# A change to a kernel

A Trainium2 kernel in Tile. Each change is traced through the code before it is run; then its result is given, and at the end why.

## The inputs

From the reference program:

~~~python
D_MODEL = 2048
BATCH = 1
SEQ = 256
DEPTH = 2
N_MIXERS = 4
HEAD_DIM = 128
N_SB_HEADS = D_MODEL // HEAD_DIM
N_FOX_HEADS = D_MODEL // HEAD_DIM
SWA_HEAD_DIM = 64
N_SWA_HEADS = D_MODEL // SWA_HEAD_DIM
N_SWA_KV_HEADS = N_SWA_HEADS // 8
WINDOW = 128
MLA_HEADS = D_MODEL // 128
Q_LORA = D_MODEL // 4
KV_LORA = D_MODEL // 8
QK_NOPE = 128
QK_ROPE = 64
V_HEAD = 128
ROPE_THETA = 10000.0
MEM_LEN = 256
MEM_HEADS = 4
MEM_HEAD_DIM = 128
D_FF = ((8 * D_MODEL // 3 + 255) // 256) * 256
CONV_WIDTH = 3
NUM_BUCKETS = 32
MAX_DISTANCE = 128
Q_BLOCK = 128
EPS = 1e-6
SB_W = N_SB_HEADS * HEAD_DIM
FOX_W = N_FOX_HEADS * HEAD_DIM
SWA_W = N_SWA_HEADS * SWA_HEAD_DIM
SWA_KV_W = N_SWA_KV_HEADS * SWA_HEAD_DIM
MLA_W = MLA_HEADS * V_HEAD
MEM_W = MEM_HEADS * MEM_HEAD_DIM
kernel_name = 'hybrid_interleaved_sb_fox_swa_mla'
~~~

The reference program's inputs, by name, type and shape:

~~~text
x: float32 [1, 256, 2048]
mem: float32 [1, 256, 2048]
positions: int32 [1, 256]
rel_bias: float32 [32, 32]
attn_norm: float32 [2, 2048]
mem_norm: float32 [2, 2048]
w_mem_kv: float32 [2, 2048, 1024]
ffn_norm: float32 [2, 2048]
ffn_w_up: float32 [2, 2048, 11264]
ffn_conv_w: float32 [2, 3, 11264]
ffn_conv_b: float32 [2, 11264]
ffn_w_down: float32 [2, 5632, 2048]
final_norm: float32 [2048]
sb_w_in: float32 [1, 2048, 6656]
sb_w_out: float32 [1, 2560, 2048]
fox_w_in: float32 [1, 2048, 6672]
fox_b_f: float32 [1, 16]
fox_w_out: float32 [1, 2560, 2048]
swa_w_in: float32 [0, 2048, 3072]
swa_sinks: float32 [0, 32]
swa_w_out: float32 [0, 2560, 2048]
mla_w_in: float32 [0, 2048, 1344]
mla_q_norm: float32 [0, 512]
mla_w_uq: float32 [0, 512, 3072]
mla_kv_norm: float32 [0, 256]
mla_w_ukv: float32 [0, 256, 4096]
mla_w_out: float32 [0, 2560, 2048]
~~~

## The kernel

This version passes the check below.

~~~python
from contextlib import ExitStack
import concourse.bass as bass
import concourse.tile as tile
from concourse import mybir
from concourse._compat import with_exitstack
from concourse.masks import make_identity
F32 = mybir.dt.float32
F32R = mybir.dt.float32r
BF16 = mybir.dt.bfloat16
AF = mybir.ActivationFunctionType
ALU = mybir.AluOpType
AX = mybir.AxisListType
P = 128
T = 256
HD = 128
MH = 4
EPS = 1e-6
SCALE = HD ** -0.5
NEG = -1e30
CW = 1024
def thirds(nf):
    a = (nf + 2) // 3
    b = (nf - a + 1) // 2
    return [a, b, nf - a - b]
class Trunk:
    def __init__(self, ctx, tc, a, out):
        self.tc, self.nc, self.a, self.out = tc, tc.nc, a, out
        self.KT = a["xT"].shape[1]
        self.NH = a["wq0"].shape[0]
        self.NF = a["wg0"].shape[0]
        pool = lambda n, b, **k: ctx.enter_context(tc.tile_pool(name=n, bufs=b, **k))
        self.cp = pool("const", 1)
        self.rawp = pool("raw", 5)
        self.whp = pool("wh", 3)
        self.wlp = pool("wl", 3)
        self.actp = pool("act", MH + max(self.NH, self.KT))
        self.vp = pool("v", 2)
        self.qkp = pool("qk", 2)
        self.tmp = pool("tmp", 8)
        self.smp = pool("soft", 3)
        self.sm = pool("small", 2)
        self.rp = pool("rp", 2)
        self.ps = pool("acc", 4, space=bass.MemoryType.PSUM)
        self.pm = pool("misc", 4, space=bass.MemoryType.PSUM)
        self.n = 0
    def nm(self, s):
        self.n += 1
        return f"{s}_{self.n}"
    def T_(self, n=384, dt=F32):
        return self.tmp.tile([P, 384], dt, tag="tmp", name=self.nm("t"))[:, :n]
    def bank(self, pool):
        tag = "acc" if pool is self.ps else "misc"
        return pool.tile([P, 512], F32, tag=tag, name=self.nm("ps"))
    def act_slot(self):
        return self.actp.tile([P, 2 * T], F32R, tag="act", name=self.nm("act"))
    def consts(self):
        nc, cp, a = self.nc, self.cp, self.a
        KT, NH = self.KT, self.NH
        def load(name, shape):
            t = cp.tile(shape, F32, tag=name, name=name)
            nc.scalar.dma_start(t, a[name])
            return t
        self.gains = load("gains", [P, 7, KT])
        self.cw = load("convw", [P, 2, 3, 2 * self.NF])
        self.cb = load("convb", [P, 2, 2 * self.NF])
        self.bf = load("bf", [P, NH])
        self.ident = cp.tile([P, P], F32, tag="ident", name="ident")
        make_identity(nc, self.ident)
        self.ones = cp.tile([P, P], F32, tag="ones", name="ones")
        nc.gpsimd.memset(self.ones, 1.0)
        self.mhalf = cp.tile([P, 2], F32, tag="mhalf", name="mhalf")
        nc.gpsimd.memset(self.mhalf, -0.5)
        self.identb = cp.tile([P, P], BF16, tag="identb", name="identb")
        nc.vector.tensor_copy(self.identb, self.ident)
        def tri(name, dt, op, inside, outside, cm, pat, base=0):
            t = self.T_(P)
            nc.gpsimd.memset(t, inside)
            nc.gpsimd.affine_select(out=t, in_=t, compare_op=op, fill=outside, base=base,
                                    pattern=[[pat, P]], channel_multiplier=cm)
            r = cp.tile([P, P], dt, tag=name, name=name)
            nc.vector.tensor_copy(r, t)
            return r
        self.negL = tri("negL", F32R, ALU.is_ge, -1.0, 0.0, 1, -1)
        self.mstrict = tri("mstrict", BF16, ALU.is_gt, 0.0, NEG, -1, 1)
        self.mcausal = tri("mcausal", BF16, ALU.is_ge, 0.0, NEG, 1, -1)
        self.U = tri("U", F32, ALU.is_ge, 1.0, 0.0, -1, 1)
        self.negones = cp.tile([P, P], F32R, tag="negones", name="negones")
        nc.vector.tensor_scalar(out=self.negones, in0=self.ones, scalar1=-1.0, scalar2=None, op0=ALU.mult)
        self.keep = cp.tile([P, 3, P], F32, tag="keep", name="keep")
        nc.gpsimd.memset(self.keep, 1.0)
        for b in (0, 2):
            nc.gpsimd.affine_select(out=self.keep[:, b, :], in_=self.keep[:, b, :], compare_op=ALU.is_gt,
                                    fill=0.0, base=0, pattern=[[1, P]], channel_multiplier=-1)
        self.sel = cp.tile([P, NH], BF16, tag="sel", name="sel")
        nc.gpsimd.memset(self.sel, 0.0)
        for b in (0, 32, 64):
            nc.gpsimd.affine_select(out=self.sel, in_=self.sel, compare_op=ALU.not_equal, fill=1.0,
                                    base=-b, pattern=[[-1, NH]], channel_multiplier=1)
    def stream(self, src):
        nc = self.nc
        n = src.shape[-1]
        raw = self.rawp.tile([P, CW], F32, tag="raw", name=self.nm("raw"))[:, :n]
        nc.sync.dma_start(raw, src)
        wh = self.whp.tile([P, CW], F32R, tag="wh", name=self.nm("wh"))[:, :n]
        wl = self.wlp.tile([P, CW], F32R, tag="wl", name=self.nm("wl"))[:, :n]
        nc.scalar.copy(wh, raw)
        nc.vector.tensor_tensor(out=wl, in0=raw, in1=wh.bitcast(F32), op=ALU.subtract)
        return wh, wl
    def mm(self, out, l, r, start=False, stop=False, **k):
        self.nc.tensor.matmul(out, l, r, start=start, stop=stop, **k)
    def mm3(self, out, lh, ll, rh, rl, start, stop, **k):
        self.mm(out, lh, rh, start, False, **k)
        self.mm(out, lh, rl, False, False, **k)
        self.mm(out, ll, rh, False, stop, **k)
    def colmm(self, ps, w, c0, acts, start, stop):
        wh, wl = w
        for i, x in enumerate(acts):
            s = slice((c0 + i) * P, (c0 + i + 1) * P)
            self.mm3(ps[:, :T], wh[:, s], wl[:, s], x[:, :T], x[:, T:],
                     start and i == 0, stop and i == len(acts) - 1)
    def col_job(self, src, acts):
        ps = self.bank(self.ps)
        per = CW // P
        for c in range(0, len(acts), per):
            part = acts[c:c + per]
            w = self.stream(src[:, c * P:(c + len(part)) * P])
            self.colmm(ps, w, 0, part, c == 0, c + per >= len(acts))
        return ps
    def row_job(self, src, acts):
        pss = [self.bank(self.ps) for _ in range(2)]
        for c in range(src.shape[0]):
            wh, wl = self.stream(src[c])
            for i in range(2):
                x = acts[2 * c + i]
                s = slice(i * 512, (i + 1) * 512)
                first = c == 0 and i == 0
                last = c == src.shape[0] - 1 and i == 1
                for b in range(2):
                    self.mm3(pss[b], x[:, b * P:(b + 1) * P], x[:, T + b * P:T + (b + 1) * P],
                             wh[:, s], wl[:, s], first, last)
        return pss
    def split(self, dst_h, dst_l, src):
        self.nc.scalar.copy(dst_h, src)
        self.nc.vector.tensor_tensor(out=dst_l, in0=src, in1=dst_h.bitcast(F32), op=ALU.subtract)
    def gain_split(self, dst, x, g):
        nc = self.nc
        nc.scalar.activation(dst[:, :T], x, AF.Copy, scale=g)
        nc.vector.scalar_tensor_tensor(out=dst[:, T:], in0=x, scalar=g, in1=dst[:, :T].bitcast(F32),
                                       op0=ALU.mult, op1=ALU.subtract)
    def add_square(self, ssq, x, first, pool=False):
        nc = self.nc
        sq = ssq if first else self.T_(T)
        if pool:
            nc.gpsimd.tensor_tensor(out=sq, in0=x, in1=x, op=ALU.mult)
        else:
            nc.scalar.activation(sq, x, AF.Square)
        if not first:
            eng = nc.gpsimd if pool else nc.vector
            eng.tensor_tensor(out=ssq, in0=ssq, in1=sq, op=ALU.add)
    def new_ssq(self):
        return self.rp.tile([P, T], F32, tag="ssq", name=self.nm("ssq"), bufs=1)
    def rnorm(self, ssq):
        nc = self.nc
        ps = self.bank(self.pm)
        for b in range(2):
            self.mm(ps[:, b:b + 1], ssq[:, b * P:(b + 1) * P], self.ones[:, 0:1], b == 0, b == 1,
                    skip_group_check=True)
        ms = self.sm.tile([P, 2], F32, tag="ms", name=self.nm("ms"))
        nc.vector.tensor_scalar(out=ms, in0=ps[:, 0:2], scalar1=1.0 / (self.KT * P), scalar2=EPS,
                                op0=ALU.mult, op1=ALU.add)
        rcol = self.sm.tile([P, 2], F32, tag="rcol", name=self.nm("rcol"))
        nc.gpsimd.tensor_tensor(out=rcol, in0=ms, in1=self.mhalf, op=ALU.pow)
        dg = self.T_(T)
        for b in range(2):
            nc.vector.tensor_scalar(out=dg[:, b * P:(b + 1) * P], in0=self.ident, scalar1=rcol[:, b:b + 1],
                                    scalar2=None, op0=ALU.mult)
        ps2 = self.bank(self.pm)
        self.mm(ps2[:, :T], self.ones, dg, True, True)
        rB = self.rp.tile([P, T], F32, tag="rB", name=self.nm("rB"))
        nc.scalar.copy(rB, ps2[:, :T])
        return rcol, rB
    def scaled_split(self, dst, ps, rB):
        t = self.T_(T)
        self.nc.vector.tensor_tensor(out=t, in0=ps[:, :T], in1=rB, op=ALU.mult)
        self.split(dst[:, :T], dst[:, T:], t)
    def row_split(self, dst, pss, rcol):
        nc = self.nc
        for b in range(2):
            s = rcol[:, b:b + 1]
            nc.scalar.activation(dst[:, b, 0], pss[b], AF.Copy, scale=s)
            nc.vector.scalar_tensor_tensor(out=dst[:, b, 1], in0=pss[b], scalar=s, in1=dst[:, b, 0].bitcast(F32),
                                           op0=ALU.mult, op1=ALU.subtract)
    def tri_values(self, v, hs, a_h, a_l):
        ps = self.bank(self.pm)
        self.mm3(ps[:, :T], v[:, 0, 0, hs], v[:, 0, 1, hs], a_h[:, :T], a_l[:, :T], True, True)
        self.mm3(ps[:, P:T], v[:, 1, 0, hs], v[:, 1, 1, hs], a_h[:, T:], a_l[:, T:], False, True,
                 skip_group_check=True)
        o = self.act_slot()
        self.split(o[:, :T], o[:, T:], ps[:, :T])
        return o
    def sb_head(self, q, k, v, hs):
        nc = self.nc
        z = self.bank(self.pm)
        self.mm3(z[:, :T], k[:, :P], k[:, T:T + P], q[:, :T], q[:, T:], True, True)
        self.mm3(z[:, T:384], k[:, P:T], k[:, T + P:], q[:, P:T], q[:, T + P:], False, True,
                 skip_group_check=True)
        zz = z[:, :384]
        e = self.T_()
        nc.scalar.activation(e, zz, AF.Abs)
        nc.scalar.activation(e, e, AF.Exp, scale=-1.0)
        nc.scalar.activation(e, e, AF.Ln, bias=1.0)
        sp = self.T_()
        nc.vector.scalar_tensor_tensor(out=sp, in0=zz, scalar=0.0, in1=e, op0=ALU.max, op1=ALU.add)
        nc.vector.tensor_tensor(out=sp, in0=sp, in1=self.keep.rearrange("p a b -> p (a b)"), op=ALU.mult)
        sh, sl = self.T_(dt=F32R), self.T_(dt=F32R)
        self.split(sh, sl, sp)
        kw = dict(stop=True, skip_group_check=True)
        for s in (sh, sl):
            self.mm(z[:, :T], self.negL, s[:, :T], **kw)
            self.mm(z[:, P:T], self.negones, s[:, T:], **kw)
            self.mm(z[:, T:384], self.negL, s[:, T:], **kw)
        self.mm(z[:, :P], self.identb, self.mstrict, **kw)
        self.mm(z[:, T:384], self.identb, self.mstrict, **kw)
        w = self.T_()
        nc.scalar.activation(w, zz, AF.Exp)
        ah, al = self.T_(dt=F32R), self.T_(dt=F32R)
        self.split(ah, al, w)
        return self.tri_values(v, hs, ah, al)
    def softmax(self, ps, parts):
        nc = self.nc
        w = self.smp.tile([P, 512], F32, tag="sm", name=self.nm("sm"))
        nmx = self.sm.tile([P, 2], F32, tag="nmx", name=self.nm("nmx"))
        den = self.sm.tile([P, 2], F32, tag="den", name=self.nm("den"))
        for i, s in enumerate(parts):
            nc.vector.tensor_reduce(out=nmx[:, i:i + 1], in_=ps[:, s], axis=AX.X, op=ALU.max, negate=True)
            nc.scalar.activation(w[:, s], ps[:, s], AF.Exp, bias=nmx[:, i:i + 1], accum_out=den[:, i:i + 1])
        rec = self.sm.tile([P, 2], F32, tag="rec", name=self.nm("rec"))
        nc.vector.reciprocal(rec, den)
        for i, s in enumerate(parts):
            nc.vector.tensor_scalar(out=w[:, s], in0=w[:, s], scalar1=rec[:, i:i + 1], scalar2=None, op0=ALU.mult)
        return w
    def fox_gates(self, xg, rcol):
        nc = self.nc
        KT, NH = self.KT, self.NH
        n = KT * NH
        raw = self.rawp.tile([P, CW], F32, tag="raw", name="wfraw")[:, :n].rearrange("p (k h) -> p k h", h=NH)
        nc.sync.dma_start(raw, self.a["wf"])
        wf = self.whp.tile([P, CW], F32R, tag="wh", name="wf")[:, :2 * n].rearrange("p (k a h) -> p k a h", a=2, h=NH)
        nc.scalar.copy(wf[:, :, 0, :], raw)
        nc.vector.tensor_tensor(out=wf[:, :, 1, :], in0=raw, in1=wf[:, :, 0, :].bitcast(F32),
                                op=ALU.subtract)
        ps = self.bank(self.pm)
        W = 2 * NH
        for k in range(KT):
            for b in range(2):
                self.mm(ps[:, b * W:(b + 1) * W], xg[k][:, b * P:(b + 1) * P],
                        wf[:, k].rearrange("p a h -> p (a h)"), k == 0 and b == 0, False, skip_group_check=True)
                self.mm(ps[:, b * W:b * W + NH], xg[k][:, T + b * P:T + (b + 1) * P], wf[:, k, 0, :],
                        False, k == KT - 1 and b == 1, skip_group_check=True)
        pv = ps[:, :2 * W].rearrange("p (b a h) -> p b a h", b=2, a=2)
        low = self.sm.tile([P, 2, NH], F32, tag="flow", name="flow")
        nc.scalar.copy(low, pv[:, :, 1, :])
        f = self.sm.tile([P, 2, NH], F32, tag="f", name="f")
        nc.vector.tensor_tensor(out=f, in0=pv[:, :, 0, :], in1=low, op=ALU.add)
        for b in range(2):
            nc.vector.scalar_tensor_tensor(out=f[:, b], in0=f[:, b], scalar=rcol[:, b:b + 1], in1=self.bf,
                                           op0=ALU.mult, op1=ALU.add)
        e = self.sm.tile([P, 2, NH], F32, tag="fe", name="fe")
        nc.scalar.activation(e, f, AF.Abs)
        nc.scalar.activation(e, e, AF.Exp, scale=-1.0)
        nc.scalar.activation(e, e, AF.Ln, bias=1.0)
        nc.vector.scalar_tensor_tensor(out=low, in0=f, scalar=0.0, in1=f, op0=ALU.max, op1=ALU.subtract)
        nc.vector.tensor_tensor(out=e, in0=e, in1=low, op=ALU.add)
        spf = self.T_(T).rearrange("p (b r) -> p b r", b=2)
        nc.gpsimd.memset(spf, 0.0)
        for r in (0, 32, 64):
            nc.vector.tensor_copy(spf[:, :, r:r + NH], e)
        ps = self.bank(self.pm)
        self.mm(ps[:, :P], spf[:, 0], self.U, True, True)
        self.mm(ps[:, P:T], spf[:, 0], self.ones, False, False, skip_group_check=True)
        self.mm(ps[:, P:T], spf[:, 1], self.U, False, True, skip_group_check=True)
        c = self.T_(T)
        nc.scalar.copy(c, ps[:, :T])
        parts = [self.tmp.tile([P, 2 * 384], BF16, tag="tmp", name=f"cpart{i}")[:, :T] for i in range(2)]
        self.c3 = self.cp.tile([P, T], BF16, tag="c3", name="c3")
        rest = self.T_(T)
        nc.vector.tensor_copy(parts[0], c)
        nc.vector.tensor_tensor(out=rest, in0=c, in1=parts[0], op=ALU.subtract)
        nc.vector.tensor_copy(parts[1], rest)
        nc.vector.tensor_tensor(out=self.c3, in0=rest, in1=parts[1], op=ALU.subtract)
        nc.vector.tensor_copy(self.c3[0:32], parts[0][0:32])
        nc.vector.tensor_copy(self.c3[32:64], parts[1][32:64])
        self.n3 = self.cp.tile([P, T], BF16, tag="n3", name="n3")
        nc.vector.tensor_scalar(out=self.n3, in0=self.c3, scalar1=-1.0, scalar2=None, op0=ALU.mult)
    def fox_head(self, q, k, v, hs, h):
        nc = self.nc
        s = self.bank(self.pm)
        kw = dict(stop=True, skip_group_check=True)
        q0 = slice(0, P)
        self.mm3(s[:, :T], q[:, P:T], q[:, T + P:], k[:, :T], k[:, T:], True, True)
        self.mm3(s[:, T:384], q[:, :P], q[:, T:T + P], k[:, :P], k[:, T:T + P], False, **kw)
        c3, n3, sel = self.c3, self.n3, self.sel[:, h:h + 1].to_broadcast([P, P])
        for j in range(2):
            self.mm(s[:, j * P:(j + 1) * P], n3[:, P:T], sel, **kw)
        self.mm(s[:, T:384], n3[:, q0], sel, **kw)
        self.mm(s[:, :T], sel, c3, **kw)
        self.mm(s[:, T:384], sel, c3[:, q0], **kw)
        self.mm(s[:, P:T], self.identb, self.mcausal, **kw)
        self.mm(s[:, T:384], self.identb, self.mcausal, **kw)
        w = self.softmax(s, [slice(0, T), slice(T, 384)])
        pt = self.bank(self.pm)
        for dst, src in ((0, 2), (1, 0), (2, 1)):
            nc.tensor.transpose(pt[:, dst * P:(dst + 1) * P], w[:, src * P:(src + 1) * P], self.ident)
        ph, pl = self.T_(dt=F32R), self.T_(dt=F32R)
        self.split(ph, pl, pt[:, :384])
        return self.tri_values(v, hs, ph, pl)
    def mem_head(self, q, h):
        nc = self.nc
        s = self.bank(self.pm)
        k = self.memk[h]
        for b in range(2):
            self.mm3(s[:, b * T:(b + 1) * T], q[:, b * P:(b + 1) * P], q[:, T + b * P:T + (b + 1) * P],
                     k[:, :T], k[:, T:], b == 0, True, skip_group_check=b == 1)
        w = self.softmax(s, [slice(0, T), slice(T, 512)])
        pt = self.bank(self.pm)
        for m in range(2):
            for b in range(2):
                nc.tensor.transpose(pt[:, m * T + b * P:m * T + (b + 1) * P],
                                    w[:, b * T + m * P:b * T + (m + 1) * P], self.ident)
        ph = self.smp.tile([P, 512], F32R, tag="sm", name=self.nm("ph"))
        pl = self.smp.tile([P, 512], F32R, tag="sm", name=self.nm("pl"))
        self.split(ph, pl, pt)
        ps = self.bank(self.pm)
        hs = slice(h * HD, (h + 1) * HD)
        for m in range(2):
            self.mm3(ps[:, :T], self.memv[:, m, 0, hs], self.memv[:, m, 1, hs],
                     ph[:, m * T:(m + 1) * T], pl[:, m * T:(m + 1) * T], m == 0, m == 1)
        o = self.act_slot()
        self.split(o[:, :T], o[:, T:], ps[:, :T])
        return o
    def mem_kv(self, l):
        nc, a, KT = self.nc, self.a, self.KT
        xm = []
        ssq = None
        if l == 0:
            ssq = self.new_ssq()
        for k in range(KT):
            if k % 4 == 0:
                raw = self.rawp.tile([P, CW], F32, tag="raw", name=self.nm("raw"))
                nc.sync.dma_start(raw, a["memT"][:, k:k + 4, :].rearrange("p a t -> p (a t)"))
            src = raw[:, (k % 4) * T:(k % 4 + 1) * T]
            t = self.act_slot()
            self.gain_split(t, src, self.gains[:, 2 + l, k:k + 1])
            if l == 0:
                self.add_square(ssq, src, k == 0, pool=True)
            xm.append(t)
        if l == 0:
            rcol, rB = self.rnorm(ssq)
            self.mrcol = self.cp.tile([P, 2], F32, tag="mrcol", name="mrcol")
            self.mrB = self.cp.tile([P, T], F32, tag="mrB", name="mrB")
            nc.vector.tensor_copy(self.mrcol, rcol)
            nc.vector.tensor_copy(self.mrB, rB)
        self.memk = []
        for h in range(MH):
            ps = self.col_job(a[f"wmk{l}"][h], xm)
            t = self.cp.tile([P, 2 * T], F32R, tag=f"memk{h}", name=self.nm("memk"))
            self.scaled_split(t, ps, self.mrB)
            self.memk.append(t)
        pss = self.row_job(a[f"wmv{l}"], xm)
        self.memv = self.cp.tile([P, 2, 2, 512], F32R, tag="memv", name=self.nm("memv"))
        self.row_split(self.memv, pss, self.mrcol)
    def mixer(self, l, ssq):
        nc, a = self.nc, self.a
        xg = self.xg
        os_, om = [], []
        for g in range(self.NH // 4):
            pss = self.row_job(a[f"wv{l}"][g], xg)
            if g == 0:
                rcol, rB = self.rnorm(ssq)
                rBs = self.rp.tile([P, T], F32, tag="rBs", name=self.nm("rBs"), bufs=1)
                nc.vector.tensor_scalar(out=rBs, in0=rB, scalar1=SCALE, scalar2=None, op0=ALU.mult)
                if l == 1:
                    self.fox_gates(xg, rcol)
            v = self.vp.tile([P, 2, 2, 512], F32R, tag="v", name=self.nm("v"))
            self.row_split(v, pss, rcol)
            for i in range(4):
                h = 4 * g + i
                hs = slice(i * HD, (i + 1) * HD)
                q = self.qkp.tile([P, 2 * T], F32R, tag="q", name=self.nm("q"))
                k = self.qkp.tile([P, 2 * T], F32R, tag="k", name=self.nm("k"))
                self.scaled_split(q, self.col_job(a[f"wq{l}"][h], xg), rBs)
                self.scaled_split(k, self.col_job(a[f"wk{l}"][h], xg), rB)
                os_.append(self.sb_head(q, k, v, hs) if l == 0 else self.fox_head(q, k, v, hs, h))
            if g == 0:
                self.mem_kv(l)
            if g == min(1, self.NH // 4 - 1):
                for h in range(MH):
                    q = self.qkp.tile([P, 2 * T], F32R, tag="q", name=self.nm("q"))
                    self.scaled_split(q, self.col_job(a[f"wqm{l}"][h], xg), rBs)
                    om.append(self.mem_head(q, h))
        return os_, om
    def project(self, parts, done):
        nc = self.nc
        for n0 in range(0, self.KT, 4):
            pss = [self.bank(self.ps) for _ in range(4)]
            for i, (src, per, acts) in enumerate(parts):
                for j in range(0, 4, per):
                    w = self.stream(src(n0 + j))
                    for m in range(per):
                        self.colmm(pss[j + m], w, m * len(acts), acts, i == 0, i == len(parts) - 1)
                        if i == len(parts) - 1:
                            x = self.x[:, n0 + j + m]
                            nc.vector.tensor_tensor(out=x, in0=pss[j + m][:, :T], in1=x, op=ALU.add)
                            done(n0 + j + m)
    def next_norm(self, g):
        ssq = self.new_ssq()
        def done(n):
            self.gain_split(self.xg[n], self.x[:, n], self.gains[:, g, n:n + 1])
            self.add_square(ssq, self.x[:, n], n == 0)
        return ssq, done
    def final_norm(self):
        ssq = self.new_ssq()
        def done(n):
            self.add_square(ssq, self.x[:, n], n == 0)
        return ssq, done
    def ffn_conv(self, ps, rB, l, j):
        nc = self.nc
        u, c = self.T_(T), self.T_(T)
        nc.vector.tensor_tensor(out=u, in0=ps[:, :T], in1=rB, op=ALU.mult)
        w = lambda t: self.cw[:, l, t, j:j + 1]
        nc.scalar.activation(c, u, AF.Identity, scale=w(2), bias=self.cb[:, l, j:j + 1])
        nc.vector.scalar_tensor_tensor(out=c[:, 1:], in0=u[:, :T - 1], scalar=w(1), in1=c[:, 1:],
                                       op0=ALU.mult, op1=ALU.add)
        nc.vector.scalar_tensor_tensor(out=c[:, 2:], in0=u[:, :T - 2], scalar=w(0), in1=c[:, 2:],
                                       op0=ALU.mult, op1=ALU.add)
        return c
    def ffn_up(self, l, j, rn):
        nc, a = self.nc, self.a
        pg = self.col_job(a[f"wg{l}"][j], self.xg)
        if not rn:
            rn.append(self.rnorm(self.ffn_ssq)[1])
        rB = rn[0]
        s = self.ffn_conv(pg, rB, l, j)
        nc.scalar.activation(s, s, AF.Silu)
        pv = self.col_job(a[f"wu{l}"][j], self.xg)
        c = self.ffn_conv(pv, rB, l, self.NF + j)
        nc.vector.tensor_tensor(out=c, in0=c, in1=s, op=ALU.mult)
        h = self.act_slot()
        self.split(h[:, :T], h[:, T:], c)
        return h
    def ffn(self, l, done):
        a = self.a
        rn, hid = [], []
        lo = 0
        for t, n in enumerate(thirds(self.NF)):
            end = min(lo + n + 2, self.NF)
            while len(hid) < end:
                hid.append(self.ffn_up(l, len(hid), rn))
            acts = hid[lo:lo + n]
            c = min((n + 1) // 2, CW // P)
            src = a[f"wd{l}{t}"]
            self.project([(lambda m: src[m][:, :c * P], 1, acts[:c]),
                          (lambda m: src[m][:, c * P:], 1, acts[c:])],
                         done if t == 2 else (lambda m: None))
            lo += n
    def run(self):
        nc, a, KT = self.nc, self.a, self.KT
        self.x = self.cp.tile([P, KT, T], F32, tag="x", name="x")
        self.xgbuf = self.cp.tile([P, KT, 2 * T], F32R, tag="xg", name="xg")
        self.xg = [self.xgbuf[:, k] for k in range(KT)]
        self.consts()
        ssq = self.new_ssq()
        for k in range(0, KT, 4):
            nc.sync.dma_start(self.x[:, k:k + 4], a["xT"][:, k:k + 4])
        for k in range(KT):
            self.gain_split(self.xg[k], self.x[:, k], self.gains[:, 0, k:k + 1])
        for k in range(KT):
            self.add_square(ssq, self.x[:, k], k == 0, pool=True)
        half = min(8, self.NH)
        for l in range(2):
            os_, om = self.mixer(l, ssq)
            self.ffn_ssq, done = self.next_norm(4 + l)
            wo, wom = a[f"wo{l}"], a[f"wom{l}"]
            parts = [(lambda n: wo[n][:, :half * P], 1, os_[:half]),
                     (lambda n: wom[n // 2], 2, om)]
            if self.NH > half:
                parts.append((lambda n: wo[n][:, half * P:], 1, os_[half:]))
            self.project(parts, done)
            ssq, done = self.next_norm(1) if l == 0 else self.final_norm()
            self.ffn(l, done)
        _, rB = self.rnorm(ssq)
        for n0 in range(0, KT, 4):
            for n in range(n0, n0 + 4):
                nc.vector.scalar_tensor_tensor(out=self.x[:, n], in0=self.x[:, n], scalar=self.gains[:, 6, n:n + 1],
                                               in1=rB, op0=ALU.mult, op1=ALU.mult)
            nc.sync.dma_start(self.out[:, n0:n0 + 4], self.x[:, n0:n0 + 4])
@with_exitstack
def trunk_kernel(ctx, tc, arrays, out):
    Trunk(ctx, tc, arrays, out).run()
def pack(i):
    import numpy as np
    f = {k: np.asarray(v) for k, v in i.items()}
    D = f["x"].shape[-1]
    KT = D // P
    NH = D // HD
    FF = f["ffn_w_down"].shape[1]
    NF = FF // P
    MW = MH * HD
    def cols(w):
        K, N = w.shape
        return np.ascontiguousarray(w.reshape(K // P, P, N // P, P).transpose(2, 1, 0, 3)).reshape(N // P, P, K)
    def rows(w):
        K, N = w.shape
        t = w.reshape(K // (2 * P), 2, P, N // 512, 512).transpose(3, 0, 2, 1, 4)
        return np.ascontiguousarray(t).reshape(N // 512, K // (2 * P), P, 1024)
    def act(x):
        return np.ascontiguousarray(x[0].T.reshape(KT, P, T).transpose(1, 0, 2))
    def vec(g):
        return g.reshape(g.shape[:-1] + (-1, P))
    o = {"xT": act(f["x"]), "memT": act(f["mem"])}
    g = np.concatenate([f["attn_norm"], f["mem_norm"], f["ffn_norm"], f["final_norm"][None]])
    o["gains"] = np.ascontiguousarray(vec(g).transpose(2, 0, 1))
    o["convw"] = np.ascontiguousarray(vec(f["ffn_conv_w"]).transpose(3, 0, 1, 2))
    o["convb"] = np.ascontiguousarray(vec(f["ffn_conv_b"]).transpose(2, 0, 1))
    o["bf"] = np.ascontiguousarray(np.broadcast_to(f["fox_b_f"], (P, NH)))
    fox = f["fox_w_in"][0]
    o["wf"] = np.ascontiguousarray(fox[:, 3 * D:3 * D + NH].reshape(KT, P, NH).transpose(1, 0, 2))
    for l, (w, wo, qm) in enumerate(((f["sb_w_in"][0], f["sb_w_out"][0], 3 * D),
                                     (fox, f["fox_w_out"][0], 3 * D + NH))):
        o[f"wq{l}"] = cols(w[:, :D])
        o[f"wk{l}"] = cols(w[:, D:2 * D])
        o[f"wv{l}"] = rows(w[:, 2 * D:3 * D])
        o[f"wqm{l}"] = cols(w[:, qm:qm + MW])
        kv = f["w_mem_kv"][l]
        o[f"wmk{l}"] = cols(kv[:, :MW])
        o[f"wmv{l}"] = rows(kv[:, MW:])[0]
        o[f"wo{l}"] = cols(wo[:D])
        m = cols(wo[D:])
        o[f"wom{l}"] = np.ascontiguousarray(m.reshape(KT // 2, 2, P, MW).transpose(0, 2, 1, 3)).reshape(KT // 2, P, 2 * MW)
        up = f["ffn_w_up"][l]
        o[f"wg{l}"] = cols(up[:, :FF])
        o[f"wu{l}"] = cols(up[:, FF:])
        lo = 0
        for t, n in enumerate(thirds(NF)):
            o[f"wd{l}{t}"] = cols(f["ffn_w_down"][l][lo * P:(lo + n) * P])
            lo += n
    return o
def kernel(**inputs):
    import numpy as np
    import concourse.bacc as bacc
    from concourse.bass_utils import run_bass_kernel_spmd
    arrays = pack(inputs)
    nc = bacc.Bacc("TRN2", target_bir_lowering=False, num_devices=1)
    aps = {k: nc.dram_tensor(f"in_{k}", v.shape, mybir.dt.from_np(v.dtype), kind="ExternalInput").ap()
           for k, v in arrays.items()}
    shape = arrays["xT"].shape
    out = nc.dram_tensor("out_y", shape, F32, kind="ExternalOutput").ap()
    with tile.TileContext(nc) as tc:
        trunk_kernel(tc, aps, out)
    r = run_bass_kernel_spmd(nc, [{f"in_{k}": v for k, v in arrays.items()}], core_ids=[0])
    y = r.results[0]["out_y"]
    KT = shape[1]
    return np.ascontiguousarray(y.transpose(1, 0, 2).reshape(KT * P, T).T)[None]
~~~

## The check

Each version is built for the chip and then run in the instruction-level simulator with its race detector on. The run must end, and the outputs must be finite and agree with the reference within bounds. A version can fail by a data race, a semaphore race, a deadlock, NaN or inf, wrong values, a read of memory that it has not written, or a refusal by the build. The simulator fills memory that was never written with NaN and refuses most reads of bytes that still belong to an earlier tile. Tile gives a tile its slot at its first write; tiles of one tag take their slots in the order in which the code first writes them, while other ready work may be reordered; a deadlock over slots is found when the kernel is built.

## Change 1, to the kernel above

~~~diff
--- before.py
+++ after.py
@@ -43,6 +43,8 @@
         self.ps = pool("acc", 4, space=bass.MemoryType.PSUM)
         self.pm = pool("misc", 4, space=bass.MemoryType.PSUM)
         self.n = 0
+        self.last = None
+        self.bg = []
     def nm(self, s):
         self.n += 1
         return f"{s}_{self.n}"
@@ -106,8 +108,29 @@
         nc.scalar.copy(wh, raw)
         nc.vector.tensor_tensor(out=wl, in0=raw, in1=wh.bitcast(F32), op=ALU.subtract)
         return wh, wl
+    def pin(self, ins):
+        if self.last is not None:
+            self.tc.add_manual_dep(ins.ins, self.last,
+                                   mybir.DependencyInfo(mybir.DependencyClass.NoSync, mybir.DependencyReason.DATA),
+                                   reason="order")
+        self.last = ins.ins.name
     def mm(self, out, l, r, start=False, stop=False, **k):
-        self.nc.tensor.matmul(out, l, r, start=start, stop=stop, **k)
+        self.pin(self.nc.tensor.matmul(out, l, r, start=start, stop=stop, **k))
+    def transpose(self, out, x):
+        self.pin(self.nc.tensor.transpose(out, x, self.ident))
+    def spawn(self, gen, delay=0):
+        self.bg.append([delay, gen])
+    def tick(self):
+        for job in list(self.bg):
+            job[0] -= 1
+            if job[0] < 0:
+                try:
+                    job[0] += next(job[1])
+                except StopIteration:
+                    self.bg.remove(job)
+    def drain(self):
+        while self.bg:
+            self.tick()
     def mm3(self, out, lh, ll, rh, rl, start, stop, **k):
         self.mm(out, lh, rh, start, False, **k)
         self.mm(out, lh, rl, False, False, **k)
@@ -118,6 +141,7 @@
             s = slice((c0 + i) * P, (c0 + i + 1) * P)
             self.mm3(ps[:, :T], wh[:, s], wl[:, s], x[:, :T], x[:, T:],
                      start and i == 0, stop and i == len(acts) - 1)
+        self.tick()
     def col_job(self, src, acts):
         ps = self.bank(self.ps)
         per = CW // P
@@ -138,6 +162,7 @@
                 for b in range(2):
                     self.mm3(pss[b], x[:, b * P:(b + 1) * P], x[:, T + b * P:T + (b + 1) * P],
                              wh[:, s], wl[:, s], first, last)
+            self.tick()
         return pss
     def split(self, dst_h, dst_l, src):
         self.nc.scalar.copy(dst_h, src)
@@ -159,7 +184,7 @@
             eng.tensor_tensor(out=ssq, in0=ssq, in1=sq, op=ALU.add)
     def new_ssq(self):
         return self.rp.tile([P, T], F32, tag="ssq", name=self.nm("ssq"), bufs=1)
-    def rnorm(self, ssq):
+    def rnorm(self, ssq, res, scaled=False):
         nc = self.nc
         ps = self.bank(self.pm)
         for b in range(2):
@@ -174,11 +199,16 @@
         for b in range(2):
             nc.vector.tensor_scalar(out=dg[:, b * P:(b + 1) * P], in0=self.ident, scalar1=rcol[:, b:b + 1],
                                     scalar2=None, op0=ALU.mult)
+        yield 0
         ps2 = self.bank(self.pm)
         self.mm(ps2[:, :T], self.ones, dg, True, True)
         rB = self.rp.tile([P, T], F32, tag="rB", name=self.nm("rB"))
         nc.scalar.copy(rB, ps2[:, :T])
-        return rcol, rB
+        res.extend([rcol, rB])
+        if scaled:
+            rBs = self.rp.tile([P, T], F32, tag="rBs", name=self.nm("rBs"), bufs=1)
+            nc.vector.tensor_scalar(out=rBs, in0=rB, scalar1=SCALE, scalar2=None, op0=ALU.mult)
+            res.append(rBs)
     def scaled_split(self, dst, ps, rB):
         t = self.T_(T)
         self.nc.vector.tensor_tensor(out=t, in0=ps[:, :T], in1=rB, op=ALU.mult)
@@ -190,15 +220,13 @@
             nc.scalar.activation(dst[:, b, 0], pss[b], AF.Copy, scale=s)
             nc.vector.scalar_tensor_tensor(out=dst[:, b, 1], in0=pss[b], scalar=s, in1=dst[:, b, 0].bitcast(F32),
                                            op0=ALU.mult, op1=ALU.subtract)
-    def tri_values(self, v, hs, a_h, a_l):
+    def tri_values(self, v, hs, a_h, a_l, o):
         ps = self.bank(self.pm)
         self.mm3(ps[:, :T], v[:, 0, 0, hs], v[:, 0, 1, hs], a_h[:, :T], a_l[:, :T], True, True)
         self.mm3(ps[:, P:T], v[:, 1, 0, hs], v[:, 1, 1, hs], a_h[:, T:], a_l[:, T:], False, True,
                  skip_group_check=True)
-        o = self.act_slot()
         self.split(o[:, :T], o[:, T:], ps[:, :T])
-        return o
-    def sb_head(self, q, k, v, hs):
+    def sb_head(self, q, k, v, hs, o):
         nc = self.nc
         z = self.bank(self.pm)
         self.mm3(z[:, :T], k[:, :P], k[:, T:T + P], q[:, :T], q[:, T:], True, True)
@@ -214,6 +242,7 @@
         nc.vector.tensor_tensor(out=sp, in0=sp, in1=self.keep.rearrange("p a b -> p (a b)"), op=ALU.mult)
         sh, sl = self.T_(dt=F32R), self.T_(dt=F32R)
         self.split(sh, sl, sp)
+        yield 2
         kw = dict(stop=True, skip_group_check=True)
         for s in (sh, sl):
             self.mm(z[:, :T], self.negL, s[:, :T], **kw)
@@ -225,7 +254,8 @@
         nc.scalar.activation(w, zz, AF.Exp)
         ah, al = self.T_(dt=F32R), self.T_(dt=F32R)
         self.split(ah, al, w)
-        return self.tri_values(v, hs, ah, al)
+        yield 1
+        self.tri_values(v, hs, ah, al, o)
     def softmax(self, ps, parts):
         nc = self.nc
         w = self.smp.tile([P, 512], F32, tag="sm", name=self.nm("sm"))
@@ -251,6 +281,7 @@
                                 op=ALU.subtract)
         ps = self.bank(self.pm)
         W = 2 * NH
+        yield 0
         for k in range(KT):
             for b in range(2):
                 self.mm(ps[:, b * W:(b + 1) * W], xg[k][:, b * P:(b + 1) * P],
@@ -275,6 +306,7 @@
         nc.gpsimd.memset(spf, 0.0)
         for r in (0, 32, 64):
             nc.vector.tensor_copy(spf[:, :, r:r + NH], e)
+        yield 1
         ps = self.bank(self.pm)
         self.mm(ps[:, :P], spf[:, 0], self.U, True, True)
         self.mm(ps[:, P:T], spf[:, 0], self.ones, False, False, skip_group_check=True)
@@ -292,7 +324,7 @@
         nc.vector.tensor_copy(self.c3[32:64], parts[1][32:64])
         self.n3 = self.cp.tile([P, T], BF16, tag="n3", name="n3")
         nc.vector.tensor_scalar(out=self.n3, in0=self.c3, scalar1=-1.0, scalar2=None, op0=ALU.mult)
-    def fox_head(self, q, k, v, hs, h):
+    def fox_head(self, q, k, v, hs, h, o):
         nc = self.nc
         s = self.bank(self.pm)
         kw = dict(stop=True, skip_group_check=True)
@@ -308,13 +340,15 @@
         self.mm(s[:, P:T], self.identb, self.mcausal, **kw)
         self.mm(s[:, T:384], self.identb, self.mcausal, **kw)
         w = self.softmax(s, [slice(0, T), slice(T, 384)])
+        yield 2
         pt = self.bank(self.pm)
         for dst, src in ((0, 2), (1, 0), (2, 1)):
-            nc.tensor.transpose(pt[:, dst * P:(dst + 1) * P], w[:, src * P:(src + 1) * P], self.ident)
+            self.transpose(pt[:, dst * P:(dst + 1) * P], w[:, src * P:(src + 1) * P])
         ph, pl = self.T_(dt=F32R), self.T_(dt=F32R)
         self.split(ph, pl, pt[:, :384])
-        return self.tri_values(v, hs, ph, pl)
-    def mem_head(self, q, h):
+        yield 1
+        self.tri_values(v, hs, ph, pl, o)
+    def mem_head(self, q, h, o):
         nc = self.nc
         s = self.bank(self.pm)
         k = self.memk[h]
@@ -322,28 +356,26 @@
             self.mm3(s[:, b * T:(b + 1) * T], q[:, b * P:(b + 1) * P], q[:, T + b * P:T + (b + 1) * P],
                      k[:, :T], k[:, T:], b == 0, True, skip_group_check=b == 1)
         w = self.softmax(s, [slice(0, T), slice(T, 512)])
+        yield 2
         pt = self.bank(self.pm)
         for m in range(2):
             for b in range(2):
-                nc.tensor.transpose(pt[:, m * T + b * P:m * T + (b + 1) * P],
-                                    w[:, b * T + m * P:b * T + (m + 1) * P], self.ident)
+                self.transpose(pt[:, m * T + b * P:m * T + (b + 1) * P], w[:, b * T + m * P:b * T + (m + 1) * P])
         ph = self.smp.tile([P, 512], F32R, tag="sm", name=self.nm("ph"))
         pl = self.smp.tile([P, 512], F32R, tag="sm", name=self.nm("pl"))
         self.split(ph, pl, pt)
+        yield 1
         ps = self.bank(self.pm)
         hs = slice(h * HD, (h + 1) * HD)
         for m in range(2):
             self.mm3(ps[:, :T], self.memv[:, m, 0, hs], self.memv[:, m, 1, hs],
                      ph[:, m * T:(m + 1) * T], pl[:, m * T:(m + 1) * T], m == 0, m == 1)
-        o = self.act_slot()
         self.split(o[:, :T], o[:, T:], ps[:, :T])
-        return o
-    def mem_kv(self, l):
+    def mem_load(self, l, xm):
         nc, a, KT = self.nc, self.a, self.KT
-        xm = []
         ssq = None
         if l == 0:
-            ssq = self.new_ssq()
+            ssq = self.rp.tile([P, T], F32, tag="rBs", name="mssq", bufs=1)
         for k in range(KT):
             if k % 4 == 0:
                 raw = self.rawp.tile([P, CW], F32, tag="raw", name=self.nm("raw"))
@@ -354,12 +386,18 @@
             if l == 0:
                 self.add_square(ssq, src, k == 0, pool=True)
             xm.append(t)
+            if k % 2:
+                yield 0
         if l == 0:
-            rcol, rB = self.rnorm(ssq)
+            res = []
+            yield from self.rnorm(ssq, res)
+            rcol, rB = res
             self.mrcol = self.cp.tile([P, 2], F32, tag="mrcol", name="mrcol")
             self.mrB = self.cp.tile([P, T], F32, tag="mrB", name="mrB")
             nc.vector.tensor_copy(self.mrcol, rcol)
             nc.vector.tensor_copy(self.mrB, rB)
+    def mem_kv(self, l, xm):
+        a = self.a
         self.memk = []
         for h in range(MH):
             ps = self.col_job(a[f"wmk{l}"][h], xm)
@@ -370,17 +408,15 @@
         self.memv = self.cp.tile([P, 2, 2, 512], F32R, tag="memv", name=self.nm("memv"))
         self.row_split(self.memv, pss, self.mrcol)
     def mixer(self, l, ssq):
-        nc, a = self.nc, self.a
-        xg = self.xg
-        os_, om = [], []
+        a, xg = self.a, self.xg
+        os_, om, xm, res = [], [], [], []
+        self.spawn(self.rnorm(ssq, res, True))
+        self.spawn(self.mem_load(l, xm), 3)
         for g in range(self.NH // 4):
             pss = self.row_job(a[f"wv{l}"][g], xg)
-            if g == 0:
-                rcol, rB = self.rnorm(ssq)
-                rBs = self.rp.tile([P, T], F32, tag="rBs", name=self.nm("rBs"), bufs=1)
-                nc.vector.tensor_scalar(out=rBs, in0=rB, scalar1=SCALE, scalar2=None, op0=ALU.mult)
-                if l == 1:
-                    self.fox_gates(xg, rcol)
+            rcol, rB, rBs = res
+            if l == 1 and g == 0:
+                self.spawn(self.fox_gates(xg, rcol))
             v = self.vp.tile([P, 2, 2, 512], F32R, tag="v", name=self.nm("v"))
             self.row_split(v, pss, rcol)
             for i in range(4):
@@ -390,20 +426,26 @@
                 k = self.qkp.tile([P, 2 * T], F32R, tag="k", name=self.nm("k"))
                 self.scaled_split(q, self.col_job(a[f"wq{l}"][h], xg), rBs)
                 self.scaled_split(k, self.col_job(a[f"wk{l}"][h], xg), rB)
-                os_.append(self.sb_head(q, k, v, hs) if l == 0 else self.fox_head(q, k, v, hs, h))
+                o = self.act_slot()
+                os_.append(o)
+                self.spawn(self.sb_head(q, k, v, hs, o) if l == 0 else self.fox_head(q, k, v, hs, h, o))
             if g == 0:
-                self.mem_kv(l)
+                self.mem_kv(l, xm)
             if g == min(1, self.NH // 4 - 1):
                 for h in range(MH):
                     q = self.qkp.tile([P, 2 * T], F32R, tag="q", name=self.nm("q"))
                     self.scaled_split(q, self.col_job(a[f"wqm{l}"][h], xg), rBs)
-                    om.append(self.mem_head(q, h))
+                    o = self.act_slot()
+                    om.append(o)
+                    self.spawn(self.mem_head(q, h, o))
         return os_, om
     def project(self, parts, done):
         nc = self.nc
         for n0 in range(0, self.KT, 4):
             pss = [self.bank(self.ps) for _ in range(4)]
             for i, (src, per, acts) in enumerate(parts):
+                if i == len(parts) - 1:
+                    self.drain()
                 for j in range(0, 4, per):
                     w = self.stream(src(n0 + j))
                     for m in range(per):
@@ -437,9 +479,7 @@
     def ffn_up(self, l, j, rn):
         nc, a = self.nc, self.a
         pg = self.col_job(a[f"wg{l}"][j], self.xg)
-        if not rn:
-            rn.append(self.rnorm(self.ffn_ssq)[1])
-        rB = rn[0]
+        rB = rn[1]
         s = self.ffn_conv(pg, rB, l, j)
         nc.scalar.activation(s, s, AF.Silu)
         pv = self.col_job(a[f"wu{l}"][j], self.xg)
@@ -451,6 +491,7 @@
     def ffn(self, l, done):
         a = self.a
         rn, hid = [], []
+        self.spawn(self.rnorm(self.ffn_ssq, rn))
         lo = 0
         for t, n in enumerate(thirds(self.NF)):
             end = min(lo + n + 2, self.NF)
@@ -470,8 +511,8 @@
         self.xg = [self.xgbuf[:, k] for k in range(KT)]
         self.consts()
         ssq = self.new_ssq()
-        for k in range(0, KT, 4):
-            nc.sync.dma_start(self.x[:, k:k + 4], a["xT"][:, k:k + 4])
+        for k in range(0, KT, 2):
+            nc.sync.dma_start(self.x[:, k:k + 2], a["xT"][:, k:k + 2])
         for k in range(KT):
             self.gain_split(self.xg[k], self.x[:, k], self.gains[:, 0, k:k + 1])
         for k in range(KT):
@@ -488,7 +529,10 @@
             self.project(parts, done)
             ssq, done = self.next_norm(1) if l == 0 else self.final_norm()
             self.ffn(l, done)
-        _, rB = self.rnorm(ssq)
+        res = []
+        self.spawn(self.rnorm(ssq, res))
+        self.drain()
+        rB = res[1]
         for n0 in range(0, KT, 4):
             for n in range(n0, n0 + 4):
                 nc.vector.scalar_tensor_tensor(out=self.x[:, n], in0=self.x[:, n], scalar=self.gains[:, 6, n:n + 1],
~~~

### Trace

1. Hunks in order.
- `__init__` gains `self.last` and `self.bg`.
- `pin` adds a NoSync edge from each matmul or transpose to the previous one. `mm` and the new `transpose` use it.
- `spawn`, `tick` and `drain` run generators. `tick` is called at the end of `colmm` and after each chunk of `row_job`.
- `rnorm` becomes a generator that fills `res`. With `scaled` it also writes a tile of tag "rBs", bufs=1.
- `tri_values`, `sb_head`, `fox_head` and `mem_head` receive `o` from outside and yield between stages. `fox_gates` yields too.
- `mem_kv` is split into `mem_load` (act slots, raw, sum of squares) and `mem_kv`. The sum of squares moves from tag "ssq" to tag "rBs", bufs=1.
- `mixer` spawns `rnorm`, `mem_load` (delay 3) and the heads. `project` drains before its last part.
- `ffn_up` reads `rn[1]`. `ffn` spawns its norm. `run` loads x in pairs of columns and drains the last norm.

2. The scheduler by hand. `job[0] -= 1`, then `if job[0] < 0: job[0] += next(job[1])`. A job with delay 0 runs on its first tick. A `yield 0` leaves it at -1, so it runs again on the next tick. A `yield 2` leaves 1, then 0, then -1: the second stage runs two ticks later. `mem_load` starts at 3 and goes 2, 1, 0, -1, so it first runs on tick 4. The loop walks `list(self.bg)`, so a removal inside it is safe. No generator calls `colmm` or `row_job`, so ticks do not nest.

3. Are the names in `res` filled before the first read? KT = 16, so `row_job` over `wv0[0]` has 16/2 = 8 chunks and gives ticks 1 to 8. Tick 1 runs `rnorm` up to `yield 0`. Tick 2 writes `rB`, extends `res`, writes `rBs` and appends it. `rcol, rB, rBs = res` comes after tick 8 with three entries present. In `ffn_up`, `col_job` has 16/8 = 2 `colmm` calls, hence two ticks, and `rn[1]` exists after the second. Both names hold.

4. Act slots: 4 + max(16, 16) = 20. `mem_load` writes 16 `xm` tiles on ticks 4 to 11. The `o` of a head gets its slot in the last stage's `split`, not at `act_slot()`. Only heads 0 to 3 are spawned before `mem_kv` issues its reads of `xm`, so at most 16 + 4 = 20 are live. The fifth head's `o` is written after the last `xm` read in code order. The count fits exactly.

5. Tag "rBs" now has two tiles in layer 0. Question: does the second tile's first write wait for something that lies behind it?
The first tile: `rBs = self.rp.tile([P, T], F32, tag="rBs", ..., bufs=1)`, first written on tick 2 by `nc.vector.tensor_scalar(out=rBs, in0=rB, scalar1=SCALE, ...)`.
The second: `ssq = self.rp.tile([P, T], F32, tag="rBs", name="mssq", bufs=1)`, first written on tick 4 with k = 0 through `add_square(ssq, src, k == 0, pool=True)`, where `sq = ssq` and GpSimd writes it.
There is one slot. `mssq` obtains it only once every accessor of `rBs` has finished.

6. Who reads `rBs`, and when? `self.scaled_split(q, self.col_job(a[f"wq{l}"][h], xg), rBs)` reads it for every head h = 0 to 15, and again for the four `wqm` queries. All these reads belong to the same Python object `rBs`, and the first of them is traced after tick 10. So `mssq`'s first write, traced on tick 4, waits for reads traced as late as g = 3, h = 15.

7. Could those reads simply run ahead of the `mssq` write? Reordering is permitted for other ready work, so the edges decide. `mem_load` runs two values of k per tick: tick 4 takes k = 0, 1 and tick 11 takes k = 14, 15. Tick 12 enters `yield from self.rnorm(ssq, res)`, whose first PE instructions are `self.mm(ps[:, b:b + 1], ssq[:, b * P:(b + 1) * P], ...)` on `mssq`. In the same stretch, ticks 9 and 10 are q of head 0 and ticks 11 and 12 are k of head 0.
Head 1's q matmuls are issued on ticks 13 and 14, after the `mssq` matmul. `pin` chains every PE instruction to its predecessor: `self.tc.add_manual_dep(ins.ins, self.last, ...)`. So head 1's q matmuls cannot be ordered before the `mssq` matmul.

8. Closing the chain: head 1's `scaled_split` with `rBs` needs head 1's q matmuls; these follow the `mssq` matmul; that needs `mssq` written; `mssq` needs the only "rBs" slot; the slot is freed after head 1's `scaled_split` (and later ones). This is a cycle, and no schedule avoids it.

9. Is the cycle owed to the pin alone? Without it, `memk` evacuation reads `self.mrB`, made from `mssq`. The four "acc" banks taken by the `memk` jobs are freed by those reads, and the `memv` banks and the q banks of g = 1 follow them in that tag's write order. The g = 1 q reads of `rBs` therefore wait on `mssq` anyway. The cycle stands by a second path.

10. Did the old code meet this? It used `self.new_ssq()`, tag "ssq", whose earlier tile was last read in the mixer's own `rnorm`, before `mem_kv`. "rBs" then had one tile per mixer call. The move of the tag is the new fact.

11. Remaining places, briefly. In layer 1, `if l == 0` skips `mssq`, so only one "rBs" tile exists there. `fox_gates` finishes on tick 11, while head 0 is spawned after tick 12, so `self.c3` and `self.n3` exist before use. The `om` tiles are complete long before `project` reads them, since the mem heads are spawned in g = 1, with g = 2 and g = 3 still to come; the last heads' `os_[half:]` come after `self.drain()`. Each q/k pair is read by the first stage one tick after spawn, within qk's two slots. For the "sm" tag with three slots, `w`, `ph`, `pl` of one mem head precede the `w` of the next, and the earlier `w` has been read by its transposes.

12. Weighing. The single-slot tag "rBs", shared by a tile live through the whole mixer and a tile that must be written and consumed in the middle of it, closes a cycle on every schedule. It is met when the build assigns slots, before any value is computed. No earlier refusal of an operand is seen: the GpSimd multiply works on SBUF operands, and the transposes keep their shapes. The forecast is a slot deadlock found at build time.

Verdict before the run: it deadlocks (chance of passing: 3 in 100).

### Result

The version deadlocked.

~~~text
DeadlockException: Deadlock detected!
Tile mssq_333 (needed by I-339, InstTensorTensor from kernel.py::179) is waiting for a slot of tag 'rBs' of pool 'rp' (bufs=1); all of that tag's slots are held by rBs_35_295.
Tile t_75_467 (needed by I-468, InstTensorTensor from kernel.py::179) is waiting for a slot of tag 'tmp' of pool 'tmp' (bufs=8); all of that tag's slots are held by t_45_343, t_50_367, t_52_373, t_58_399, t_60_405, t_65_429, t_67_435, t_73_461.
Tile wh_138_796 (needed by I-798, InstTensorCopy from kernel.py::108) is waiting for a slot of tag 'wh' of pool 'wh' (bufs=3); all of that tag's slots are held by wh_117_661, wh_127_717, wh_132_752.
Tile raw_154_889 (needed by I-890, InstDMACopy from kernel.py::105) is waiting for a slot of tag 'raw' of pool 'raw' (bufs=5); all of that tag's slots are held by raw_137_794, raw_146_841, raw_42_334, raw_71_456, raw_90_550.
If the tiles on a line above must be live at the same time, raise bufs= for their tag or give some of them another tag.
  line 602, in kernel: with tile.TileContext(nc) as tc:
~~~

## Trying a fix

Steps 5 to 8 hold: `mssq_333`, needed by I-339, waits for the one 'rBs' slot held by `rBs_35_295`, whose later reads sit behind it. A repair can supply another slot; `new_ssq()` gives tag "ssq", whose earlier tile is last read on tick 1, at no cost in space.

~~~diff
--- before.py
+++ after.py
@@ -376,5 +376,5 @@
         ssq = None
         if l == 0:
-            ssq = self.rp.tile([P, T], F32, tag="rBs", name="mssq", bufs=1)
+            ssq = self.new_ssq()
         for k in range(KT):
             if k % 4 == 0:
~~~

The old sum of squares is read on tick 1, the memory one is written from tick 4 and read on tick 12, and the next comes in `project`, so the single slot suffices. Tag "rBs" keeps one tile per mixer. Recounted in code order, act reaches exactly 20 of 20 and "sm" 3 of 3; tmp stays under 8 and raw and wh fit. The main risk is a hidden fault outside slots. Chance of passing: 90 in 100.

The patched version passed the check.

The run confirms that the shared slot was the fault and that no second one that the check sees lay behind it; the patched version was not run on a chip. The patch cures the fault and keeps the pin, the generators and the early memory load. It gives up only the separate tag: the memory sum now waits for the matmuls of tick 1 on the mixer's sum, as tag "ssq" has one slot. No other printed place needs mending.

## Why change 1 failed

The rule that decides the case comes from the check's description and the message: tiles of one tag take their slots in the order of their first writes, and a tile waits while all slots are held. With bufs=1, every use of the older tile must be able to finish before the newer one is written. Before the change `new_ssq()` and the code's order protected these lines: the mixer's own `rnorm` had read the older "ssq" tile before `mem_kv` began.

On a chip. The build stops while the instructions are being ordered, so no program exists and nothing reaches a chip.

The trace in hindsight. Two details were false, without effect on the forecast: in step 1, `tri_values` takes `o` but has no yield, only its callers yield; in step 2, a `yield 0` leaves -1 only the first time, after which the counter falls by one a tick, which changes no tick counted here. Steps 5 to 8 decided it and hold. Step 9's second path, without `pin`, follows from the four "acc" banks but was not run. The trace did not foresee the "tmp", "wh" and "raw" lines, which are consequences, and so missed that the full "tmp" tag also holds back head 0's read of `rBs`: its `scaled_split` needs a "tmp" tile first written after the squares that wait for `mssq`. It named no second fault, and the patched version met none.

To carry over. When a tile moves to another tag, find the tile whose slot it must take (with bufs=1, the one before it) and check that no use of that older tile depends, through data, a pinned engine order or another tag's slots, on the newcomer being written.
